# A change to a kernel

A Trainium2 kernel in raw Bass. Each change is traced through the code before it is run; then its result is given, and at the end why.

## The inputs

From the reference program:

~~~python
D_MODEL = 1024
BATCH = 1
SEQ = 512
DEPTH = 2
N_MIXERS = 2
N_A_LAYERS = (DEPTH + 1) // 2
N_B_LAYERS = DEPTH // 2
EPS = 1e-6
HG_HEADS = 6
HG_KDIM = 128
HG_VDIM = 128
HG_CHUNK = 64
HG_F = HG_HEADS * HG_KDIM
HG_V = HG_HEADS * HG_VDIM
MLA_HEADS = 6
MLA_Q_LORA = 384
MLA_KV_LORA = 256
MLA_NOPE = 128
MLA_ROPE = 64
MLA_QK = MLA_NOPE + MLA_ROPE
MLA_VDIM = 128
ROPE_THETA = 10000.0
Q_BLOCK = 128
MEM_LEN = 256
MEM_HEADS = 4
MEM_HDIM = 64
MEM_W = MEM_HEADS * MEM_HDIM
MIX_W = 768
OUT_W = MIX_W + MEM_W
HG_IN_W = 2 * HG_F + 2 * HG_V + MEM_W
MLA_IN_W = MLA_Q_LORA + MLA_KV_LORA + MLA_ROPE + MEM_W
D_FF = 2816
CONV_W = 3
DEPTH_2 = 1
CTX_LEN = 256
GRID_W = 64
W_CONV = 512
W_FNO = 512
N_FGROUPS = 4
N_HEADS = 8
HEAD_DIM = 64
W_ATTN = N_HEADS * HEAD_DIM
WIN_H = 8
WIN_W = 16
Q_BLOCK_W = 16
K_BLOCK_W = 2 * WIN_W
N_BRANCH = 3
NEG_INF = -1e30
D_IN = 4 * W_CONV + 2 * W_FNO + 4 * W_ATTN + N_BRANCH * D_MODEL
KV_LO = 4 * W_CONV + 2 * W_FNO + W_ATTN
def setup_inputs(seed=0):
    out = dict(first_inputs(seed))
    for name, value in second_inputs(seed + 1).items():
        if name != "x":
            out[name + "_2"] = value
    return out
def setup_inputs(seed=0):
    import zlib
    import numpy as np
    out = dict(_drawn_inputs(seed))
    spreads = {}
    factors = {'mix_norm_g': 3.416,
     'ffn_norm_g': 2.847,
     'mem_norm_g': 8.0,
     'mem_q_norm_g': 8.0,
     'mem_k_norm_g': 8.0,
     'conv_b': 2.941,
     'hg_lb_logits': 2.729,
     'hg_out_norm_g': 4.768,
     'mla_qa_norm_g': 8.0,
     'mla_kva_norm_g': 8.0,
     'mla_q_norm_g': 8.0,
     'mla_k_norm_g': 8.0,
     'ctx_2': 8.0,
     'c_ctx_2': 3.944,
     'norm_g_2': 5.454,
     'b_ada_2': 8.0,
     'b_in_2': 8.0,
     'b_conv_2': 64.0,
     'rpb_2': 200.0,
     'w_br_c_2': 2.769}
    for name, (base, spread) in spreads.items():
        noise = np.random.default_rng([zlib.crc32(name.encode()), seed]).standard_normal(out[name].shape)
        drawn = base * np.exp(spread * noise) if base else spread * noise
        out[name] = __import__('jax').numpy.asarray(drawn.astype(out[name].dtype))
    for name, factor in factors.items():
        out[name] = (out[name] * factor).astype(out[name].dtype)
    return out
~~~

## The kernel

This version passes the check below. Parts that the changes do not touch are left out, as marked.

~~~python
from contextlib import ExitStack
import numpy as np
import concourse.bass as bass
from concourse import mybir
from concourse.alu_op_type import AluOpType as ALU
F32, F32R, U32, I32 = mybir.dt.float32, mybir.dt.float32r, mybir.dt.uint32, mybir.dt.int32
ACT = mybir.ActivationFunctionType
AX = mybir.AxisListType.X
P, T, D, KC = 128, 512, 1024, 8
NMEM = 256
FF = 2816
FC = FF // P
HH = 6
SLOT = 2048
# ... lines 15 to 19 left out
S_M = S_Z0 + 6
# ... lines 21 to 70 left out
def build(nc, dr, out):
    KB = 1024
    base = 16512
    RAW, WHI, WLO, HR, XT, CONST, SCR, WORK = (base + KB * k for k in (0, 16, 32, 48, 80, 96, 106, 118))
    def at(name, off, shape, dt=F32):
        return nc.alloc_sbuf_tensor_at(name, shape, dt, offset=off)
    wraw = at("wraw", RAW, [P, 2, SLOT])
    whi = at("whi", WHI, [P, 2, SLOT], F32R)
    wlo = at("wlo", WLO, [P, 2, SLOT], F32R)
# ... lines 80 to 86 left out
    rstdn = at("rstdn", so + 176 * 4, [P, T])
# ... lines 88 to 91 left out
    sqacc, rstd = scr[:, 0, :], scr[:, 1, :]
    tb = [scr[:, 2, :], scr[:, 3, :]]
# ... lines 94 to 102 left out
    memT = w("memT", 60, [P, KC, NMEM])
    msq = w("msq", 68, [P, 3, NMEM])
    mtok = w("mtok", 76, [P, 2, D])
# ... lines 106 to 163 left out
    ps = nc.alloc_psum_tensor("ps", [P, 8, T], F32)
    def cc(name, a=0, n=None):
        return con[:, COFF[name] + a:COFF[name] + a + (n or dict(CON)[name])]
# ... lines 167 to 177 left out
    with ExitStack() as ctx:
# ... lines 179 to 181 left out
        hi_ready, lo_ready = sem("hi_ready"), sem("lo_ready")
# ... lines 183 to 186 left out
        tr, ev = sem("tr"), sem("ev")
        sq_ready, sq_added, sum_ready, rstd_ready = sem("sq_ready"), sem("sq_added"), sem("sum_ready"), sem("rstd_ready")
        msq_ready, msq_added = sem("msq_ready"), sem("msq_added")
# ... lines 190 to 192 left out
        ch_act, ch_dve = sem("ch_act"), sem("ch_dve")
# ... lines 194 to 258 left out
        def _(sp):
# ... lines 260 to 262 left out
            def load(s, src):
                if s >= 2:
                    sp.wait_ge(lo_ready, s - 1)
                wd = src.shape[1]
                sp.dma_start(wraw[:, s % 2, 0:wd], src).then_inc(raw_ready[s % 2], 16)
            def load_many(s0, n, dram):
# ... lines 269 to 273 left out
                with sp.Fori(0, (n - i0) // 2) as i:
                    for u in range(2):
                        s = s0 + i0 + u
                        src = dram[bass.ds(2 * i + (i0 + u), 1), :, :].rearrange("a p n -> (a p) n")
                        sp.wait_ge(lo_ready, 2 * i + (s - 1))
                        sp.dma_start(wraw[:, s % 2, 0:wd], src).then_inc(raw_ready[s % 2], 16)
# ... lines 280 to 283 left out
            with sp.Fori(0, (S_O0 - 3) // 2) as i:
                for u in range(2):
                    src = dr["w0"][bass.ds(2 * i + (2 + u), 1), :, :].rearrange("a p n -> (a p) n")
                    sp.wait_ge(lo_ready, 2 * i + (1 + u))
                    sp.dma_start(wraw[:, u, :], src).then_inc(raw_ready[u], 16)
# ... lines 289 to 303 left out
        def _(pe):
# ... lines 305 to 311 left out
            def wv(par, cols, width=256, off=0, n=P):
                return lambda a, k: (whi, wlo)[a][:, par, k * cols + off:k * cols + off + n]
            def hv_(k0=0):
                return lambda a, k: (hh, hl)[a][:, k0 + k, :]
            def first_slot(S, q, ready=split_done, act=None, order=range(8)):
                x = act or hv_()
                pe.wait_ge(lo_ready, S + 1)
# ... lines 319 to 326 left out
            def raw_slot(S, nx, n, free):
                pe.wait_ge(emptied, free)
                first_slot(S, 8 * nx, nx_lo)
                norm_sum(n)
            def slot_loop(S, n, body, lead=1, q=None, early=False, raw=None):
# ... lines 332 to 334 left out
                if raw is not None:
                    raw_slot(S, *raw)
                    pe.wait_ge(emptied, S)
                    pe.wait_ge(lo_ready, S + 2)
                    body((S + 1) % 2).then_inc(used, 1)
                    i0 = 2
                elif q is not None:
                    first_slot(S, q)
                    if not i0:
                        pe.wait_ge(lo_ready, S + 2)
                        body((S + 1) % 2).then_inc(used, 1)
                        i0 = 2
                elif i0:
                    pe.wait_ge(lo_ready, S + 1)
# ... lines 349 to 352 left out
                if m == 1:
                    for u in range(2):
                        s = S + i0 + u
                        pe.wait_ge(emptied, max(s - lead, S - 1 if early else S))
                        pe.wait_ge(lo_ready, s + 1)
                        body(s % 2).then_inc(used, 1)
                    return
                with pe.Fori(0, m) as i:
                    for u in range(2):
                        s = S + i0 + u
                        pe.wait_ge(emptied, 2 * i + (s - lead))
                        pe.wait_ge(lo_ready, 2 * i + (s + 1))
# ... lines 365 to 370 left out
            def ada_slot(a):
                if a >= 4:
                    pe.wait_ge(ada_row, a // 2 - 1)
                pe.wait_ge(ada_in[a % 3], 16 * (a // 3 + 1))
                for k in range(8):
                    g = 32 * (k % 4)
                    last = mm(ps[g:g + 32, 6 + a // 2 % 2, a % 2 * 256:a % 2 * 256 + 256], cspad[:, k, :],
                              ada[:, a % 3, k * 256:(k + 1) * 256], start=(k < 4), stop=(k >= 4))
                last.then_inc(ada_used, 1)
            pe.wait_ge(c_in, 16)
            for n in range(8):
                if n % 2 == 0:
                    pe.wait_ge(x_in[n // 2], 16)
                if n >= 2:
                    pe.wait_ge(ev, n - 1)
                for tt in range(4):
                    last = nc.tensor.transpose(ps[:, 4 + n % 2, tt * P:(tt + 1) * P], xtok[:, tt, n * P:(n + 1) * P], cc("ident"))
                last.then_inc(tr, 1)
            def norm_sum(n):
                pe.wait_ge(sq_added, 8 * n + 7)
                mm(ps[:, 7, :], cc("ones"), sqacc, start=True, stop=False)
                pe.wait_ge(sq_ready, 8 * n + 8)
                mm(ps[:, 7, :], cc("ones"), tb[1], start=False, stop=True).then_inc(sum_ready, 1)
            def out_slots(S, q, early=False, act=None, order=range(8)):
                x = act or hv_()
                def body(par):
                    return plain(par, x)
                pe.wait_ge(emptied, S - 1 if early else S)
                first_slot(S, q, act=x, order=order)
# ... lines 400 to 402 left out
                pe.wait_ge(lo_ready, s + 1)
# ... lines 404 to 416 left out
            def out_rest(S, order, ready, q, act):
                pe.wait_ge(lo_ready, S + 2)
# ... lines 419 to 422 left out
                pe.wait_ge(lo_ready, S + 3)
                plain(S % 2, act).then_inc(used, 1)
                pe.wait_ge(emptied, S + 2)
                pe.wait_ge(lo_ready, S + 4)
# ... lines 427 to 432 left out
            def mid_slot(s):
                if s > 1:
                    pe.wait_ge(emptied, s - 1)
                pe.wait_ge(lo_ready, s + 1)
                plain(s % 2).then_inc(used, 1)
            first_slot(S_Z0, 0, nx_lo)
# ... lines 439 to 444 stand in the diff
                pe.wait_ge(ev, 8 + n - 1)
                for j in range(4):
# ... lines 447 to 458 stand in the diff
            for a in range(7, 10):
                ada_slot(a)
            mid_slot(4)
            for a in range(10, 12):
                ada_slot(a)
            mid_slot(5)
            def ada_transposes(n0, n):
                for j in range(n0, n0 + n):
                    b, c = 4 + (j - n0) // 4, (j - n0) % 4 * P
                    last = nc.tensor.transpose(ps[:, b, c:c + P], arow[:, j // 2, j % 2 * P:j % 2 * P + P], cc("ident"))
# ... lines 469 to 471 left out
            def mem_proj(l):
                def act(a, k):
                    return (mh, ml)[a][l][:, k, :]
                s = S_M + 2 * l
                pe.wait_ge(split_done, Q_MEM + 8 * l + 8)
                pe.wait_ge(emptied, s - 1)
                pe.wait_ge(lo_ready, s + 1)
                for b in range(2):
                    last = three(ps[:, 2 * (s % 2), b * NMEM:(b + 1) * NMEM], wv(s % 2, 256, off=b * P), act, 8)
# ... lines 481 to 483 left out
                pe.wait_ge(lo_ready, s + 1)
                for mt in range(2):
                    last = three(ps[:, 2 * (s % 2), mt * NMEM:(mt + 1) * NMEM], wv(s % 2, 256, n=256),
                                 lambda a, k: act(a, k)[:, mt * P:(mt + 1) * P], 8, moving_w=True)
# ... lines 488 to 490 left out
            for tt in range(4):
                nc.tensor.transpose(ps[:, 6, tt:tt + 1], rstdn[0:1, tt * P:(tt + 1) * P], cc("ident")[0:1, 0:1])
# ... lines 493 to 515 left out
            for k in range(8):
# ... lines 517 to 535 left out
                if b == 0:
                    pe.wait_ge(emptied, s)
                    pe.wait_ge(lo_ready, s + 1)
# ... lines 539 to 544 left out
            def key_transposes(n):
                pe.wait_ge(lv_k, 13 + n // 3)
                if n >= 2:
                    pe.wait_ge((st_ta, st_td)[n % 2], n // 2)
                for c in range(3):
                    last = nc.tensor.transpose(ps[:, n % 2, c * P:(c + 1) * P], hk[:, n, c * P:(c + 1) * P], cc("ident"))
                last.then_inc(st_tr, 1)
            def key_values(n):
                pe.wait_ge((st_ta, st_td)[n % 2], n // 2 + 1)
                if n >= 2:
                    pe.wait_ge(st_s, n - 1)
                else:
                    pe.wait_ge(emptied, S_O0)
                for c in range(3):
                    last = mm(ps[:, 6 + n % 2, c * P:(c + 1) * P], hkT[:, n, c, :], hv[:, c, n * P:(n + 1) * P],
                              start=True, stop=True)
                last.then_inc(st_kv, 1)
# ... lines 562 to 572 left out
            def head_sum(h):
# ... lines 574 to 578 left out
                mm(ps[:, 4 + h % 2, :], cc("ones"), sqbuf(h), start=True, stop=True).then_inc(ho_sum, 1)
            def mem_scores(n):
                t = slice(n % 4 * P, n % 4 * P + P)
                for e in range(2):
                    r = slice(64 * e, 64 * e + 64)
                    last = mm(ps[:, e, 0:NMEM], qm0[r, n // 4, t], km0[r, n // 4, :], start=True, stop=True)
                last.then_inc(e_sc, 1)
            def mem_transposes(n):
                if n == 0:
                    pe.wait_ge(st_s, HH)
                else:
                    pe.wait_ge(e_pt, n)
                for e in range(2):
                    pe.wait_ge(e_pn, 2 * n + e + 1)
                    for c in range(2):
                        last = nc.tensor.transpose(ps[:, 6, (2 * e + c) * P:(2 * e + c + 1) * P], prm0[n % 2][:, e, c * P:(c + 1) * P], cc("ident"))
                last.then_inc(e_tp, 1)
            def mem_values(n):
# ... lines 597 to 600 left out
                for c in range(2):
                    for e in range(2):
                        h = 2 * (n // 4) + e
                        last = mm(ps[64 * e:64 * e + 64, 7, t], vm0[:, c, h * 64:(h + 1) * 64], ptm0[:, e, c, :],
# ... lines 605 to 615 stand in the diff
                if n < 5:
                    head_out(n + 1)
                if n < 6:
                    head_sum(n)
                else:
                    if n == 6:
                        pe.wait_ge(ho_u, 6)
                        pe.wait_ge(ho_sq, 6)
                        pe.wait_ge(lo_ready, S_O0 + 1)
# ... lines 625 to 634 left out
            def ffn(S_U, S_D, layer):
                slot_loop(S_U, 22, plain, raw=(2 * layer + 1, 2 * layer + 1, S_U - 1))
                pe.wait_ge(f_lo, 22 * layer + 11)
                with pe.Fori(0, 4) as i:
                    for n in range(2):
                        s = S_D + 2 * n
                        pe.wait_ge(emptied, 4 * i + (s - 2))
                        for hf in range(2):
                            pe.wait_ge(lo_ready, 4 * i + (s + hf + 1))
# ... lines 644 to 646 left out
                            for k in range(11):
                                for m, (a, b) in enumerate(((0, 0), (0, 1), (1, 0))):
                                    last = mm(ps[:, 4 + n, :], (whi, wlo)[a][:, par, k * P:(k + 1) * P],
# ... lines 650 to 655 left out
            pe.wait_ge(lo_ready, S_Z1 + 2)
# ... lines 657 to 660 left out
            pe.wait_ge(lo_ready, S_Z1 + 3)
# ... lines 662 to 664 left out
            pe.wait_ge(lo_ready, s + 1)
            for b in range(2):
                last = three(ps[:, 2 * (s % 2) + b, :], wv(s % 2, 256, off=b * P), hv_(), 8)
                if b == 0:
                    hn_sums(H_C1, [whole("ones")] * 3)
            last.then_inc(used, 1)
            def job(pr, k):
# ... lines 672 to 684 left out
                if k < 3:
                    if k == 0:
                        pe.wait_ge(lo_ready, s + 1)
# ... lines 688 to 691 left out
                elif k < 5:
                    if k == 3:
                        pe.wait_ge(lo_ready, s + 2)
# ... lines 695 to 706 left out
                elif k == 8:
                    pe.wait_ge(m_sq, 5 * pr + 5)
                    for g, x in enumerate((0, 1, 3, 4)):
                        mm(ps[32 * g:32 * g + 32, bank, :], cc("ones", 0, 32), sqt[:, x, :], start=True, stop=False)
                    for g in range(4):
                        r = slice(64 * g, 64 * g + 64) if g < 2 else slice(0, 64)
                        last = mm(ps[32 * g:32 * g + 32, bank, :], con[r, COFF["ones"]:COFF["ones"] + 32], (sqt[r, 2, :], sqk[r, :])[g // 2],
                                  start=False, stop=True)
                elif k == 9:
                    pe.wait_ge(m_rs, pr + 1)
                    for x in range(4):
                        last = nc.tensor.transpose(ps[:, bank, x * P:(x + 1) * P], rstd4[:, x * P:(x + 1) * P], cc("ident"))
                else:
                    g = k - 8
                    last = mm(ps[:, bank, :], con[32 * g:32 * g + 1, COFF["ones"]:COFF["ones"] + P], rstd4[32 * g:32 * g + 1, :],
# ... lines 722 to 724 left out
            def step_scores(n):
                if n < 8:
                    hp, t = n // 4, slice(n % 4 * P, n % 4 * P + P)
                    for e in range(2):
                        r = slice(64 * e, 64 * e + 64)
                        last = mm(ps[:, e, 0:NMEM], z1[r, hp, t], km1[r, hp, :], start=True, stop=True)
# ... lines 731 to 768 left out
                last = nc.tensor.transpose(ps[:, 7, tt:tt + 1], rstd2[0:1, tt * P:(tt + 1) * P], cc("ident")[0:1, 0:1])
# ... lines 770 to 773 left out
            for n in range(21):
# ... lines 775 to 783 left out
                            last = nc.tensor.transpose(ps[:, 4 + e, c * P:(c + 1) * P], prm[(n - 1) % 2][:, e, c * P:(c + 1) * P], cc("ident"))
                        last.then_inc(g_tp, 1)
                if n >= 17:
                    if n == 17:
                        pe.wait_ge(m_ev, taken(2, 11))
                        pe.wait_ge(lo_ready, S_O1 + 1)
# ... lines 790 to 803 left out
            def ctx_tr(n):
                if n >= 2:
                    pe.wait_ge(ev, 12 + n - 1)
                for j in range(4):
                    k, mt = 2 * n + j // 2, j % 2
                    last = nc.tensor.transpose(ps[:, 4 + n % 2, j * P:(j + 1) * P], ctok[:, mt, k * P:(k + 1) * P], cc("ident"))
# ... lines 810 to 816 left out
            pe.wait_ge(lo_ready, S_QKV + 3)
            pe.wait_ge(emptied, S_QKV + 1)
            plain(S_QKV % 2).then_inc(used, 1)
            pe.wait_ge(msq_added, 16)
            mm(ps[:, 6, 0:NMEM], cc("ones"), csq[:, 2, :], start=True, stop=True).then_inc(sum_ready, 1)
# ... lines 822 to 827 left out
            for s in (S_QKV + 3, S_QKV + 4):
                pe.wait_ge(emptied, s - 1)
                pe.wait_ge(lo_ready, s + 1)
                plain(s % 2)
                kv_ctx(s % 2).then_inc(used, 1)
            for u in range(2):
                s = S_QKV + 5 + u
                pe.wait_ge(emptied, s - 1)
                pe.wait_ge(lo_ready, s + 1)
                kv_ctx(s % 2).then_inc(ctx_used, 1)
                plain(s % 2).then_inc(used, 1)
                for j in (2 * u, 2 * u + 1):
                    pe.wait_ge(vt_c, j + 1)
                    for q in range(3):
# ... lines 842 to 844 left out
                        for i in range(4 if q < 2 else 2):
                            src = vtmp[:, j % 2, (4 * q + i) * P:(4 * q + i + 1) * P] if q < 2 else wvc[:, j, i * P:(i + 1) * P]
                            last = nc.tensor.transpose(ps[:, 6 + n % 2, i * P:(i + 1) * P], src, cc("ident"))
# ... lines 848 to 870 left out
            for n in range(17):
# ... lines 872 to 875 left out
                if n:
                    for e in range(2):
# ... lines 878 to 881 left out
                        for c in range(4):
                            last = nc.tensor.transpose(ps[:, 6 + e, c * P:(c + 1) * P], pr2[:, e, c * P:(c + 1) * P], cc("ident"))
                        last.then_inc(w_tp, 1)
                if n < 16:
                    s, m = W_FILL + n // 4, n // 2
                    if n % 4 == 0:
                        pe.wait_ge(lo_ready, s + 1)
# ... lines 889 to 903 left out
            pe.wait_ge(lo_ready, S_GC + 4)
            pe.wait_ge(emptied, S_GC + 3)
            plain((S_GC + 3) % 2).then_inc(used, 1)
            def branch(S, q, xh, xl):
                pe.wait_ge(split_done, q + 4)
                for s in (S, S + 1):
                    pe.wait_ge(emptied, S)
                    pe.wait_ge(lo_ready, s + 1)
# ... lines 912 to 943 left out
            norm_sum(5)
            for k in range(8):
# ... lines 946 to 948 left out
                for tt in range(4):
                    last = nc.tensor.transpose(ps[:, k % 2, tt * P:(tt + 1) * P], yT[:, k, tt * P:(tt + 1) * P], cc("ident"))
                last.then_inc(y_tr, 1)
        @block.gpsimd
        def _(pool):
            def lo(s, i=None, wd=SLOT):
                n = s + 1 if i is None else 2 * i + (s + 1)
                pool.wait_ge(hi_ready, n)
                nc.gpsimd.tensor_tensor(wlo[:, s % 2, 0:wd], wraw[:, s % 2, 0:wd], whi[:, s % 2, 0:wd].bitcast(F32),
                                        ALU.subtract).then_inc(lo_ready, 1)
            def lo_many(s0, n, wd=SLOT):
                if n % 2:
                    lo(s0, wd=wd)
                s0 += n % 2
                if n < 2:
                    return
                with pool.Fori(0, n // 2) as i:
# ... lines 966 to 972 stand in the diff
                h = 1 << k - 1
                for hf in range(2):
                    n = 2 * k + hf - 2
# ... lines 976 to 985 left out
            lo_many(S_O0 + 1, S_D0 - S_O0 - 1)
            lo_many(S_D0, 16, DSLOT)
            lo_many(S_Z1, 4)
# ... lines 989 to 1015 left out
            lo_many(S_O1 + 1, S_D1 - S_O1 - 1)
            lo_many(S_D1, 16, DSLOT)
            lo_many(S_QKV, 8)
# ... lines 1019 to 1037 left out
            lo_many(S_GC + 5, NS - S_GC - 5)
        @block.scalar
        def _(act):
# ... lines 1041 to 1045 left out
            def load_ada(a):
                if a >= 3:
                    act.wait_ge(ada_used, a - 2)
                act.dma_start(ada[:, a % 3, :], dr["wada"][a]).then_inc(ada_in[a % 3], 16)
            def conv(s, i=None, step=2):
# ... lines 1051 to 1058 left out
                A(whi[:, s % 2, 0:wd], wraw[:, s % 2, 0:wd], ACT.Copy).then_inc(hi_ready, 1)
            def conv_upto(n):
                while state["conv"] <= min(n, NS - 1):
                    conv(state["conv"])
                    state["conv"] += 1
            def hi(dst, src=None, wd=T):
                q = state["q"]
                act.wait_ge(t_ready, q + 1)
                A(dst, (src if src is not None else tb[q % 2])[:, 0:wd], ACT.Copy).then_inc(thi_ready, 1)
# ... lines 1068 to 1070 left out
            def squares(n, wait, ks=range(8)):
                for k in ks:
# ... lines 1073 to 1076 left out
                    A(tb[k % 2], xT[:, k, :], ACT.Square).then_inc(sq_ready, 1)
            def rnorm(i, src, dst, scale, eps):
                act.wait_ge(sum_ready, i + 1)
                link(A(dst, src, ACT.Ln, bias=eps, scale=scale))
                A(dst, dst, ACT.Exp, scale=-0.5).then_inc(rstd_ready, 1)
# ... lines 1082 to 1086 left out
            def x_chunk(k):
                act.wait_ge(ev, k + 1)
# ... lines 1089 to 1093 left out
            act.dma_start(mtok[:], dr["mem"].rearrange("a (t p) d -> p (a t) d", p=P)).then_inc(m_in, 16)
            for a in range(3):
                load_ada(a)
            for k in range(4, 8):
                x_chunk(k)
# ... lines 1099 to 1113 stand in the diff
            load_ada(6)
            conv_upto(4)
            for a in range(7, 10):
                load_ada(a)
            conv_upto(5)
            load_ada(10)
            load_ada(11)
            for l in range(2):
# ... lines 1122 to 1128 stand in the diff
                    if wait:
                        wait()
                    if i >= 2:
                        act.wait_ge(hn_mm, i - 1)
# ... lines 1133 to 1139 left out
            for l in range(2):
                conv_upto(S_M + 2 * l + 2)
                hn_sq_(H_KM + l, [(lambda: act.wait_ge(emptied, S_M + 2 * l + 1), (km0, km1)[l][:].rearrange("p a b -> p (a b)"))])
                conv_upto(S_M + 2 * l + 3)
            for l in range(2):
                hn_ln(H_KM + l, 1.0 / 64, cc("e1"))
# ... lines 1146 to 1160 left out
            def query_root(j):
                b = ps[:, 4 + j, :]
                act.wait_ge(hn_mm, HN_AT[H_QM0 + j + 1])
                link(A(b, b, ACT.Ln, bias=cc("e64"), scale=1.0))
                A(b, b, ACT.Exp, scale=-0.5).then_inc(hn_rstd, 1)
# ... lines 1166 to 1175 left out
                A(oh0[:, 6 + hp, :], ps[:, 7, :], ACT.Copy).then_inc(y_hi, 1)
            keys_by_token(0)
            act.wait_ge(emptied, S_O0)
            A(hgate[:, 4:6, :], hgate[:, 4:6, :], ACT.Silu).then_inc(g_act, 1)
# ... lines 1180 to 1187 stand in the diff
                    act.wait_ge(e_mx, n + 1)
                    if n >= 2:
                        act.wait_ge(e_tp, n - 1)
                    for e in range(2):
                        c = 2 * (n % 2) + e
                        A(prm0[n % 2][:, e, :], ps[:, e, 0:NMEM], ACT.Exp, bias=nmx[:, c:c + 1],
# ... lines 1194 to 1198 left out
                if n < 5:
                    head_square(n + 1)
                b = ps[:, 4 + n % 2, :]
                if n < 6:
# ... lines 1203 to 1209 stand in the diff
                conv_upto(S + 1)
                conv_upto(S + 2)
                for j in range(4):
                    conv_upto(S + j + 1)
                    for k in (2 * j, 2 * j + 1):
# ... lines 1215 to 1222 left out
                        A(tb[k % 2], xT[:, k, :], ACT.Square).then_inc(sq_ready, 1)
# ... lines 1224 to 1226 left out
            rnorm(2, ps[:, 7, :], rstdn[:], 1.0 / D, cc("e1"))
            def ffn_up(S, layer):
# ... lines 1229 to 1231 left out
                act.wait_ge(hi_ready, S + 2)
# ... lines 1233 to 1250 left out
            def ffn_down(S, n, g=None):
                for k in range(8):
# ... lines 1253 to 1259 left out
                    A(tb[k % 2], xT[:, k, :], ACT.Square).then_inc(sq_ready, 1)
# ... lines 1261 to 1266 left out
            rnorm(3, ps[:, 7, :], rstdn[:], 1.0 / D, cc("e1"))
            act.wait_ge(hi_ready, S_Z1 + 2)
# ... lines 1269 to 1296 left out
            hn_ln(H_C1, 1.0 / 384, cc("e1"))
# ... lines 1298 to 1303 left out
            hn_ln(H_C1 + 1, 1.0 / 256, cc("e1"))
# ... lines 1305 to 1380 left out
            def ctx_squares(half):
                for n in range(4 * half, 4 * half + 4):
                    act.wait_ge(ev, 12 + n // 2 + 1)
                    act.wait_ge(msq_added, 8 + n - 1)
# ... lines 1385 to 1392 left out
            for k in range(8):
                hi(ch[:, k, :], wd=NMEM)
# ... lines 1395 to 1480 left out
            rnorm(7, ps[:, 7, :], rstd, 1.0 / D, cc("e1"))
# ... lines 1482 to 1485 left out
        def _(dve):
            V = nc.vector
            TT, TS, STT = V.tensor_tensor, V.tensor_scalar, V.scalar_tensor_tensor
            link = Chain(dve, ch_dve)
            state = {"q": 0, "pend": None}
            def flush():
# ... lines 1492 to 1495 left out
                TT(dl, src, dh.bitcast(F32), ALU.subtract).then_inc(split_done, 1)
                state["pend"] = None
            def split(emit, dh, dl, src=None, wd=T):
                q = state["q"]
                t = (src if src is not None else tb[q % 2])[:, 0:wd]
# ... lines 1501 to 1506 left out
            def add_sq(n, k):
# ... lines 1508 to 1512 left out
                elif k:
                    dve.wait_ge(sq_added, i)
                    TT(sqacc, sqacc, tb[k % 2], ALU.add).then_inc(sq_added, 1)
                else:
                    V.tensor_copy(sqacc, tb[k % 2]).then_inc(sq_added, 1)
            def add_msq(buf, n, k):
                i = 8 * n + k
                dve.wait_ge(msq_ready, i + 1)
                if k:
                    dve.wait_ge(msq_added, i)
                    TT(buf[:, 2, :], buf[:, 2, :], buf[:, k % 2, :], ALU.add).then_inc(msq_added, 1)
                else:
                    V.tensor_copy(buf[:, 2, :], buf[:, k % 2, :]).then_inc(msq_added, 1)
            def lo_x(nx, g, k):
# ... lines 1527 to 1538 stand in the diff
                dve.wait_ge(used, s + 1)
            def bank(s, b):
                return ps[:, 2 * (s % 2) + b, :]
            def copy(dst, src):
# ... lines 1543 to 1548 left out
            def take_z0(s):
                j = s - S_Z0 if s < S_M else s - S_Z0B + 6
                empty(s)
                if 6 <= j < 9:
                    for q in range(2):
                        for a in range(2):
                            last = TS(hv[:, 2 * q + a, (j - 6) * 256:(j - 5) * 256], bank(s, q)[:, 256 * a:256 * a + 256],
                                      rtok[:, 2 * q + a:2 * q + a + 1], None, ALU.mult)
                else:
                    dst, n = (hq, 0) if j < 3 else (hk, 6) if j < 6 else (qm0, 18) if j < 10 else (hgate, 20)
                    for b in range(2):
                        last = TT(dst[:, 2 * j + b - n, :], bank(s, b) if j < 6 else ps[:, 6 + b, :], rstdn[:], ALU.mult)
                last.then_inc(emptied, 1)
            def ada_rows(r):
                dve.wait_ge(ada_used, 2 * r + 2)
                V.tensor_copy(arow[:, 2 * r:2 * r + 2, :].rearrange("p a b -> p (a b)"), ps[:, 6 + r % 2, :]).then_inc(ada_row, 1)
            def ada_groups(b0, n):
                dve.wait_ge(ada_t, b0 // 4 + 1)
                V.tensor_reduce(mod[:, 8 * b0:8 * b0 + 8 * n].rearrange("p (n c) -> p n c", c=2),
                                ps[:, 4:4 + n, :].rearrange("p b (n g r) -> p (b n) r g", g=4, r=32)[:, :, 0:2, :],
                                AX, ALU.add).then_inc(ada_sum, 1)
            for n in range(4):
                dve.wait_ge(tr, 8 + n + 1)
                V.tensor_copy(memT[:, 2 * n:2 * n + 2, :].rearrange("p a b -> p (a b)"), ps[:, 4 + n % 2, :]).then_inc(ev, 1)
            dve.wait_ge(rstd_ready, 1)
            take_z0(0)
            ada_rows(0)
            for k in range(8):
                add_msq(msq, 0, k)
            take_z0(1)
            ada_rows(1)
            take_z0(2)
            ada_rows(2)
            take_z0(3)
            ada_rows(3)
            ada_rows(4)
            take_z0(4)
            ada_rows(5)
# ... lines 1587 to 1598 stand in the diff
            link(TT(mod.rearrange("p (n c) -> p n c", c=2), mod.rearrange("p (n c) -> p n c", c=2),
                    vv("bada", 0, 24).unsqueeze(2).to_broadcast([P, 24, 2]), ALU.add))
            TS(gsc, mod[:, 16:32], 1.0, None, ALU.add).then_inc(mod_ready, 1)
            dve.wait_ge(mod_ready, 1)
            link(TT(gsc.rearrange("p (n c) -> p n c", c=2), gsc.rearrange("p (n c) -> p n c", c=2),
                    vv("ng2", 0, 8).unsqueeze(2).to_broadcast([P, 8, 2]), ALU.mult))
            for l in range(2):
                s = S_M + 2 * l
                empty(s)
                V.tensor_copy((km0, km1)[l][:].rearrange("p a b -> p (a b)"), bank(s, 0)).then_inc(emptied, 1)
                empty(s + 1)
                V.tensor_copy((vm0, vm1)[l][:].rearrange("p a b -> p (a b)"), bank(s + 1, 0)).then_inc(emptied, 1)
# ... lines 1611 to 1613 left out
            l3 = vv("lb", 0, 18).rearrange("p (r h) -> p r h", h=HH)
            mxl, e3, sl = lbx[:, 18:24], lbx[:, 0:18].rearrange("p (r h) -> p r h", h=HH), lbt
            link(TT(mxl, l3[:, 0, :], l3[:, 1, :], ALU.max))
            link(TT(mxl, mxl, l3[:, 2, :], ALU.max))
            TT(e3, l3, mxl.unsqueeze(1).to_broadcast([P, 3, HH]), ALU.subtract).then_inc(g_dve, 1)
            take_z0(S_Z0B)
# ... lines 1620 to 1622 left out
            link(V.reciprocal(sl, sl))
# ... lines 1624 to 1626 left out
            for h in range(HH):
# ... lines 1628 to 1631 left out
            take_z0(S_Z0B + 1)
            take_z0(S_Z0B + 2)
            SC = float(P) ** -0.5
            dve.wait_ge(g_act, 3)
            for k in range(8):
                for hf in range(2):
                    dve.wait_ge(lv_mm, 2 * k + hf + 1)
                    if k == 0:
                        for h in range(3 * hf, 3 * hf + 3):
                            last = STT(out=hA[:, h, :].rearrange("p (c t) -> p c t", t=P), in0=ps[:, h, :].rearrange("p (c t) -> p c t", t=P),
                                       scalar=SC, in1=cc("ident").unsqueeze(1).to_broadcast([P, 4, P]), op0=ALU.mult, op1=ALU.mult)
# ... lines 1643 to 1655 left out
                    V.copy_predicated(dst, msk.unsqueeze(1).to_broadcast([P, 12, n, h]), src).then_inc(lv_cp, 1)
                if k % 2:
                    take_z0(S_Z0B + 3 + k // 2)
            dve.wait_ge(lv_t, 14)
            link(V.tensor_copy(chunk_decay.rearrange("p (h c) -> p h c", c=4), hb[:].rearrange("p h (c t) -> p h c t", t=P)[:, :, :, P - 1]))
            def keys_by_token(n):
                dve.wait_ge(st_tr, n + 1)
                V.tensor_copy(hkT[:, n, 0:3, :], ps[:, n % 2, 0:3 * P].rearrange("p (c k) -> p c k", k=P)).then_inc(st_td, 1)
            def states(n):
                dve.wait_ge(st_kv, n + 1)
                for c in range(3):
                    kvp = ps[:, 6 + n % 2, c * P:(c + 1) * P]
                    if c == 0:
                        ins = copy(hS[:, 0, n, :], kvp)
                    else:
                        ins = STT(out=hS[:, c, n, :], in0=hS[:, c - 1, n, :], scalar=chunk_decay[:, n * 4 + c:n * 4 + c + 1], in1=kvp,
                                  op0=ALU.mult, op1=ALU.add)
                    if c < 2:
                        link(ins)
                ins.then_inc(st_s, 1)
            def query_norm(j):
                dve.wait_ge(hn_rstd, H_QM0 + j + 1)
                STT(out=qm0[:, j, :], in0=qm0[:, j, :], scalar=vv("mq0"), in1=ps[:, 4 + j, :], op0=ALU.mult, op1=ALU.mult).then_inc(hn_done, 1)
            def gated(h):
                dve.wait_ge(ho_mm, h + 1)
                if h in (0, 4):
                    dve.wait_ge(g_act, 4 + h // 4)
                if h >= 2:
                    dve.wait_ge(y_t, h - 1)
                dve.wait_ge(ho_sq, h + 1)
                TT(tb[h % 2], ps[:, 2 + h % 2, :], hgate[:, h, :], ALU.mult).then_inc(ho_u, 1)
            def head_norm(h):
# ... lines 1688 to 1690 left out
                STT(out=b, in0=tb[h % 2], scalar=vv("hgo"), in1=b, op0=ALU.mult, op1=ALU.mult).then_inc(y_t, 1)
            def low(k, bank_, n):
                dve.wait_ge(y_hi, n + 1)
                TT(ol0[:, k, :], ps[:, bank_, :], oh0[:, k, :].bitcast(F32), ALU.subtract).then_inc(y_lo, 1)
            keys_by_token(1)
            states(0)
# ... lines 1697 to 1714 stand in the diff
                    dve.wait_ge(e_ex, 2 * n + 2)
                    link(V.reciprocal(rc[:, c:c + 2], sm[:, c:c + 2]))
                    for e in range(2):
                        x = prm0[n % 2][:, e, :]
# ... lines 1719 to 1735 stand in the diff
                dve.wait_ge(sq_ready, sq_count[s])
                dve.wait_ge(raw_ready[s % 2], 16 * (s // 2 + 1))
                V.tensor_copy(whi[:, s % 2, :], wraw[:, s % 2, :]).then_inc(hi_ready, 1)
# ... lines 1739 to 1767 left out
            def ffn_up(S, layer):
                cw = VOFF[f"cw{layer}"]
                b0 = 22 * layer
                dve.wait_ge(rstd_ready, 2 * layer + 3)
                with dve.Fori(0, 11) as i:
                    for u in range(2):
# ... lines 1774 to 1779 left out
                        TT(pa, pa, rstdn[:], ALU.mult).then_inc(f_sc, 1)
                        TT(pb, pb, rstdn[:], ALU.mult).then_inc(f_sc, 1)
# ... lines 1782 to 1797 left out
                        TT(gl[:].rearrange("p c t -> p (c t)")[:, sl_], a,
                           gh[:].rearrange("p c t -> p (c t)")[:, sl_].bitcast(F32), ALU.subtract).then_inc(f_lo, 1)
# ... lines 1800 to 1816 left out
            link(V.tensor_copy(rtmp[:, 0, :], posi[:]))
# ... lines 1818 to 1829 left out
            def lat_lo(c):
                dve.wait_ge(nl_hi, c - 1)
                STT(out=ll[:, c - 2, :], in0=z1[:, c, :], scalar=vv("qa", c - 2) if c < 5 else vv("kva", c - 5),
                    in1=lh[:, c - 2, :].bitcast(F32), op0=ALU.mult, op1=ALU.subtract).then_inc(nl_lo, 1)
            dve.wait_ge(rstd_ready, 4)
            for s in range(S_Z1, S_UQ):
                empty(s)
                for b in range(2):
                    last = TT(z1[:, 2 * (s - S_Z1) + b, :], bank(s, b), rstdn[:], ALU.mult)
# ... lines 1839 to 1844 left out
            def job(pr, k):
# ... lines 1846 to 1866 left out
                elif k == 9:
                    q = 8 * pr
                    V.tensor_copy(rqt[:, q:q + 8].rearrange("p (i e) -> p i e", e=2),
# ... lines 1870 to 1890 left out
            V.tensor_copy(identr[:], cc("ident"))
# ... lines 1892 to 1896 left out
            for n in range(20):
                wd, c = chunks(n) * P, 2 * (n % 2)
                dve.wait_ge(g_sc, n + 1)
                if n < 8:
                    V.tensor_reduce(nmx[:, c:c + 2], ps[:, 0:2, 0:wd], AX, ALU.max, negate=True).then_inc(g_mx, 1)
# ... lines 1902 to 1915 left out
                if n == 0:
                    dve.wait_ge(tok_mm, 1)
                    V.tensor_copy(rtok, ps[:, 7, 0:4]).then_inc(tok_ready, 1)
# ... lines 1919 to 1931 left out
            def norm_mod(i, src, rs, K, c, dh, dl, wd):
                dve.wait_ge(rstd_ready, i)
# ... lines 1934 to 1940 left out
            def ctx_in_half(half):
                for n in (2 * half, 2 * half + 1):
                    dve.wait_ge(tr, 12 + n + 1)
                    V.tensor_copy(ctxT[:, 2 * n:2 * n + 2, :].rearrange("p a b -> p (a b)"), ps[:, 4 + n % 2, :]).then_inc(ev, 1)
# ... lines 1945 to 1994 left out
            def take_o(p):
                cb, hp = p // 4, p % 4
                dve.wait_ge(w_pv, p + 1)
                V.tensor_copy(wq[:, hp, cb * P:(cb + 1) * P], ps[:, 3, 0:P]).then_inc(w_o, 1)
            for n in range(18):
# ... lines 2000 to 2003 left out
                if n < 16:
                    dve.wait_ge(w_sc, n + 1)
                    for e in range(2):
# ... lines 2007 to 2010 left out
                        V.tensor_reduce(nmx[:, u % 4:u % 4 + 1], ps[:, 4 + e, :], AX, ALU.max, negate=True).then_inc(w_mx, 1)
# ... lines 2012 to 2117 left out
            dve.wait_ge(rstd_ready, 8)
# ... lines 2119 to 2219 left out
~~~

## The check

Each version is built for the chip and then run in the instruction-level simulator with its race detector on. The run must end, and the outputs must be finite and agree with the reference within bounds. A version can fail by a data race, a semaphore race, a deadlock, NaN or inf, wrong values, a read of memory that it has not written, or a refusal by the build. The simulator fills memory that was never written with NaN and refuses most reads of bytes that still belong to an earlier tile.

## Change 1, to the kernel above

~~~diff
--- before.py
+++ after.py
@@ -439,6 +439,7 @@
             pe.wait_ge(ada_cs, 1)
             for a in range(2):
                 ada_slot(a)
+            mid_slot(1)
             norm_sum(0)
             pe.wait_ge(m_in, 16)
             for n in range(4):
@@ -447,12 +448,11 @@
                     k, mt = 2 * n + j // 2, j % 2
                     last = nc.tensor.transpose(ps[:, 4 + n % 2, j * P:(j + 1) * P], mtok[:, mt, k * P:(k + 1) * P], cc("ident"))
                 last.then_inc(tr, 1)
-            mid_slot(1)
-            pe.wait_ge(msq_added, 8)
-            mm(ps[:, 4, 0:NMEM], cc("ones"), msq[:, 2, :], start=True, stop=True).then_inc(sum_ready, 1)
             for a in range(2, 4):
                 ada_slot(a)
             mid_slot(2)
+            pe.wait_ge(msq_added, 8)
+            mm(ps[:, 4, 0:NMEM], cc("ones"), msq[:, 2, :], start=True, stop=True).then_inc(sum_ready, 1)
             for a in range(4, 7):
                 ada_slot(a)
             mid_slot(3)
@@ -605,11 +605,15 @@
                                   start=(c == 0), stop=(c == 1))
                 last.then_inc(e_pv, 1)
             key_transposes(0)
-            for n in range(HH):
-                if n + 1 < HH:
-                    key_transposes(n + 1)
+            for n in range(3):
+                key_transposes(n + 1)
                 key_values(n)
+            key_transposes(4)
             head_out(0)
+            key_values(3)
+            key_transposes(5)
+            key_values(4)
+            key_values(5)
             pe.wait_ge(hn_done, H_QM0 + 2)
             mem_scores(0)
             for n in range(9):
@@ -966,7 +970,7 @@
                     for u in range(2):
                         lo(s0 + u, i, wd)
             nc.gpsimd.memset(cspad[:], 0.0).then_inc(cs_zero, 1)
-            lo_many(0, S_M + 4)
+            lo_many(2, S_M + 2)
             for s in range(S_Z0B, S_Z0B + 5):
                 lo(s)
             for k in range(1, 8):
@@ -1099,15 +1103,15 @@
             act.wait_ge(k_in, 16)
             conv_upto(1)
             squares(0, lambda k: None)
+            conv_upto(2)
+            load_ada(3)
+            load_ada(4)
             rnorm(0, ps[:, 7, :], rstdn[:], 1.0 / D, cc("e1"))
-            conv_upto(2)
             for n in range(8):
                 act.wait_ge(ev, 8 + n // 2 + 1)
                 if n >= 2:
                     act.wait_ge(msq_added, n - 1)
                 A(msq[:, n % 2, :], memT[:, n, :], ACT.Square).then_inc(msq_ready, 1)
-            load_ada(3)
-            load_ada(4)
             conv_upto(3)
             rnorm(1, ps[:, 4, 0:NMEM], msq[:, 2, :], 1.0 / D, cc("e1"))
             load_ada(5)
@@ -1122,7 +1126,8 @@
                 conv_upto(5 + l)
                 for k in range(8):
                     hi(mh[l][:, k, :], wd=NMEM)
-            conv_upto(7)
+                    if l == 1 and k == 1:
+                        conv_upto(7)
             def hn_sq_(r, tiles):
                 for j, (wait, x) in enumerate(tiles):
                     i = HN_AT[r] + j
@@ -1180,8 +1185,8 @@
             nc.scalar.preload_act_table_set("natural_log_exp_and_others")
             keys_by_token(2)
             query_root(0)
+            query_root(1)
             keys_by_token(4)
-            query_root(1)
             head_square(0)
             for n in range(9):
                 if n < 8:
@@ -1203,7 +1208,7 @@
                     act.wait_ge(ho_sum, n + 1)
                     link(A(b, b, ACT.Ln, bias=cc("e1"), scale=1.0 / P))
                     A(b, b, ACT.Exp, scale=-0.5).then_inc(ho_rs, 1)
-                if n == 4:
+                if n == 5:
                     conv_upto(S_O0 + 1)
             mem_hi(1)
             def out_proj(S, n, g=None):
@@ -1527,12 +1532,18 @@
                 dve.wait_ge(nx_hi, 8 * nx + k + 1)
                 STT(out=hl[:, k, :], in0=xT[:, k, :], scalar=vv(g, k), in1=hh[:, k, :].bitcast(F32),
                     op0=ALU.mult, op1=ALU.subtract).then_inc(nx_lo, 1)
+            def lo_w(s):
+                dve.wait_ge(hi_ready, s + 1)
+                TT(wlo[:, s, :], wraw[:, s, :], whi[:, s, :].bitcast(F32), ALU.subtract).then_inc(lo_ready, 1)
             for n in range(8):
                 dve.wait_ge(tr, n + 1)
                 V.tensor_copy(xT[:, n, :], ps[:, 4 + n % 2, :]).then_inc(ev, 1)
+                if n == 1:
+                    lo_w(0)
                 if n >= 1:
                     lo_x(0, "mix0", n - 1)
             lo_x(0, "mix0", 7)
+            lo_w(1)
             for n in range(8):
                 add_sq(0, n)
             def empty(s):
@@ -1587,12 +1598,12 @@
             dve.wait_ge(rstd_ready, 2)
             for l in range(2):
                 for k in range(8):
+                    if l == 1 and k == 4:
+                        take_z0(5)
                     split(lambda t: STT(out=t, in0=memT[:, k, :], scalar=vv(f"mem{l}", k), in1=msq[:, 2, :],
                                         op0=ALU.mult, op1=ALU.mult), mh[l][:, k, :], ml[l][:, k, :], wd=NMEM)
                 flush()
-                if l == 0:
-                    take_z0(5)
-                    ada_groups(0, 4)
+            ada_groups(0, 4)
             ada_groups(4, 2)
             link(V.tensor_copy(rtok, ps[:, 6, 0:4]))
             dve.wait_ge(ada_sum, 2)
@@ -1697,18 +1708,19 @@
             keys_by_token(3)
             states(1)
             keys_by_token(5)
+            query_norm(0)
+            query_norm(1)
             states(2)
-            query_norm(0)
             states(3)
-            query_norm(1)
+            gated(0)
             states(4)
-            states(5)
-            gated(0)
             for n in range(9):
                 if n < 8:
                     c = 2 * (n % 2)
                     dve.wait_ge(e_sc, n + 1)
                     V.tensor_reduce(nmx[:, c:c + 2], ps[:, 0:2, 0:NMEM], AX, ALU.max, negate=True).then_inc(e_mx, 1)
+                if n == 0:
+                    states(5)
                 if 1 <= n < 7:
                     head_norm(n - 1)
                 if n < 8:
@@ -1719,17 +1731,18 @@
                         TS(x, x, rc[:, c + e:c + e + 1], None, ALU.mult).then_inc(e_pn, 1)
                 if n < 5:
                     gated(n + 1)
-                if 1 <= n < 6:
-                    low(n - 1, 4 + (n - 1) % 2, n - 1)
                 if n == 5:
+                    low(4, 4, 4)
                     low(6, 7, 5)
-                if n == 6:
-                    low(5, 5, 6)
                 if n:
                     dve.wait_ge(e_tp, n)
                     if n >= 2:
                         dve.wait_ge(e_pv, n - 1)
                     V.tensor_copy(ptm0[:].rearrange("p e c t -> p (e c t)"), ps[:, 6, :]).then_inc(e_pt, 1)
+                if 1 <= n < 5:
+                    low(n - 1, 4 + (n - 1) % 2, n - 1)
+                if n == 6:
+                    low(5, 5, 6)
             low(7, 7, 7)
             def round_slot(s):
                 dve.wait_ge(used, s - 1)
~~~

### Trace

1. The diff, in order.
- PE: `mid_slot(1)` (banks 2, 3) moves before `norm_sum(0)` (bank 7). The `msq_added` wait and the msq sum (bank 4) move behind `ada_slot(2)`, `ada_slot(3)` and `mid_slot(2)`.
- PE: `head_out(0)` moves between key steps; `key_transposes` uses banks 0, 1 and `key_values` banks 6, 7.
- Pool: `lo_many(0, S_M + 4)` becomes `lo_many(2, S_M + 2)`.
- ScalarE: `conv_upto(2)`, `load_ada(3)` and `load_ada(4)` come before `rnorm(0, ...)`.
- ScalarE: `conv_upto(7)` goes into the second `hi` loop; `query_root(1)` precedes `keys_by_token(4)`; `conv_upto(S_O0 + 1)` runs at n == 5.
- DVE: the new `lo_w` takes slots 0 and 1 (`wlo`, `lo_ready`).
- DVE: `take_z0(5)` goes inside the split loop and `ada_groups(0, 4)` after it.
- DVE: `query_norm`, `gated(0)`, `states(5)` and `low` move.

2. Does `mid_slot(1)` run safely before `norm_sum(0)`? For s = 1 its only wait is `lo_ready` >= 2. Its matmuls go to banks 2 and 3, while slot 0 went to banks 0 and 1, and neither pair is bank 7. The supplier is `lo_w(1)` on DVE, which waits `hi_ready` >= 2 from `conv_upto(1)`. ScalarE issues that before `squares(0, ...)`, and `lo_w(1)` itself needs no sum. No cycle forms here.

3. Which waits went away with the moved msq sum? In the old order PE ran `norm_sum(0)`, four mem transposes, `mid_slot(1)`, `pe.wait_ge(msq_added, 8)`, the msq sum, then `ada_slot(2)`. `msq_added` reaches 8 only after eight msq squares, and ScalarE issued those after `rnorm(0, ps[:, 7, :], rstdn[:], ...)`. The old `ada_slot(2)` was therefore behind the end of the bank 7 read. In the new order that wait stands after `ada_slot(3)` and `mid_slot(2)`.

4. Where does `ada_slot(2)` write? `ps[g:g + 32, 6 + a // 2 % 2, a % 2 * 256:...]` with a = 2 gives bank 6 + 1 = 7, columns 0 to 255. Since g takes 0, 32, 64 and 96, all four quadrants are written. a = 3 gives bank 7, columns 256 to 511. `norm_sum(0)` writes `ps[:, 7, :]` and raises `sum_ready` to 1. ScalarE then does `act.wait_ge(sum_ready, 1)` and reads all of bank 7 with `ACT.Ln`. Reader and new writer share both bank and bytes.

5. Does any remaining wait put `ada_slot(2)` after that Ln?
- `if a >= 4` skips the `ada_row` wait for a = 2.
- `ada_in[2]` >= 16 comes from `load_ada(2)`, issued before `x_chunk(4)`.
- `m_in` >= 16 comes from a load issued earlier still.
- The mem transposes wait `ev` >= 8 + n - 1, at most 10 at n = 3. DVE raises `ev` to 10 after its second memT copy, which waits only `tr`. Ahead of it on DVE are `lo_x`, `lo_w` and `add_sq`, fed by chunk copies, conversions and squares, all issued on ScalarE before `rnorm(0)`.
- The first DVE wait on the root, `dve.wait_ge(rstd_ready, 1)`, stands after all four memT copies.

None of these depends on the Ln.

6. Could `ada_slot(3)` be held? a % 3 = 0, so it waits `ada_in[0]` >= 32 from `load_ada(3)`. That load now precedes `rnorm(0)` in the ScalarE queue and waits only `ada_used` >= 1. It gives no order either, and `ada_slot(2)` comes first anyway. `mid_slot(2)` does wait `emptied` >= 1, which depends on `rstd_ready`, but it is issued after both ada slots.

7. Does hardware queue order help? TensorE and ScalarE have separate streams and only semaphores order them. The Trainium skill's PSUM page says a TensorE write and a ScalarE access to one bank and quadrant at once is a collision, and that the chip does not arbitrate. PE order puts `norm_sum(0)` before `ada_slot(2)`, but says nothing of the consumer. Sixteen transposes may often give the Ln time to finish, yet no ordering edge exists for a race detector.

8. Do two producers of `lo_ready` clash? Pool's first step, `lo(2)`, waits `hi_ready` >= 3, so it follows `conv(2)`, which now comes after `squares(0, ...)` on ScalarE. If the squares wait on `sq_added` for their two `tb` buffers (lines 1073 to 1076, left out), that reaches `add_sq`, which DVE issues after `lo_w(1)`. The counts fit: slots 0 and 1 give 2, and `lo_many(2, ...)` continues with 3. With the buffer waits omitted from the print, this question stays open in form, and no fault is shown.

9. Can `lo_w(0)` at n == 1 hang? It needs `conv(0)` before ScalarE demands `ev` >= 3. Lines 1089 to 1093, which could hold that conversion, are left out. The printed lines do not settle it.

10. Does the delayed msq sum deadlock? `load_ada(5)` follows `rnorm(1)`, needing `sum_ready` 2. PE reaches that sum after ada slots 2 and 3, whose loads are already issued, and `mid_slot(2)`, whose `emptied` 1 comes from `take_z0(0)` after `rnorm(0)`. DVE then supplies `add_msq` without needing slot 5. The chain ends.

11. The later key order: `key_values(5)` waits `st_s` >= 4, met by `states(0)` to `states(3)`, all before `gated(0)`. `gated(0)` waits `ho_mm` >= 1, and PE issues `head_out(0)` before `key_values(3)`. `states(5)` after the first max still precedes DVE's `e_tp` wait, so `mem_transposes(0)` gets `st_s` = 6. The `head_out` body is left out. The printed waits show no cycle.

12. Weighing. The certain finding is the lost order between ScalarE's Ln of bank 7 in `rnorm(0)` and `ada_slot(2)`'s write of bank 7. It lies near the start of the kernel and holds on every schedule as a missing edge. The possible hang at `lo_w(0)` rests on unseen lines and ranks lower. The forecast is a data race on PSUM bank 7.

Verdict before the run: it fails with a data race (chance of passing: 6 in 100).

### Result

The version failed with a data race.

~~~text
PsumBankConflict: PSUM bank conflict (core 0): PE WRITE(ps) and the earlier Activation READ(ps) both use PSUM bank 7, partitions 0-31, and nothing orders them: the earlier instruction is Activation instruction #30 and engine PE is only synchronized with Activation instructions through #26.
Prior Instruction I-7264 : ACT Activation wait:S[sum_ready]>=1 out=[dt.float32@rstdn_58_set:[[512, 128], [1, 512]]] in=[dt.float32@ps_set+3584:[[4096, 128], [1, 512]], dt.float32@con_55_set+257:[[1222, 128], [1, 1]], 0.0009765625, 0] func=ActivationFunctionType.Ln  update:S[ch_act]++1
Current Instruction I-571 :  PE Matmult wait:S[ada_in2]>=16 out=[dt.float32@ps_set+3584:[[4096, 32], [1, 256]]] in=[dt.float32@ada_63_set+4096:[[6144, 128], [1, 256]], dt.float32@cspad_65_set:[[256, 128], [1, 32]]] start_tensor_calc=True stop_tensor_calc=False tile_size=(128, 32) tile_position=(0, 0) 
~~~

## Trying a fix

Steps 4 and 5 found it: the PE write I-571, held only by `ada_in2` >= 16, is `ada_slot(2)`, and Activation #30 (I-7264) is the bank 7 `Ln`. PE is synchronized through #26 only. PE must wait for `rstd_ready` >= 1 before `ada_slot(2)`; the moved sum can stay.

~~~diff
--- before.py
+++ after.py
@@ -449,4 +449,5 @@
                     last = nc.tensor.transpose(ps[:, 4 + n % 2, j * P:(j + 1) * P], mtok[:, mt, k * P:(k + 1) * P], cc("ident"))
                 last.then_inc(tr, 1)
+            pe.wait_ge(rstd_ready, 1)
             for a in range(2, 4):
                 ada_slot(a)
~~~

The `Exp` that raises `rstd_ready` follows the linked `Ln`, so the wait covers the bank 7 read. No cycle shows: `rnorm(0)` needs `norm_sum(0)`, and `load_ada(4)` needs `ada_used` 2, both issued earlier on PE. The second `rstd_ready` increment follows the later msq sum, so it comes after this wait. The main risk is a second fault in the reordered head and `low` steps, whose bodies are partly left out. Chance of passing: 77 in 100.

The patched version passed the check.

The run confirms that the added wait removes the conflict and that no hang or second fault shows; it was not run on a chip. The patch cures the fault. It gives up overlap of `ada_slot(2)` and `ada_slot(3)` with the root, the `Exp` included. Returning the `msq_added` wait ahead of them would also mend it, but takes back a moved line. "held only by" is too strong: `ada_in2` >= 16 is the wait that the message prints on I-571, but PE had also passed earlier waits, the `ev` waits among them. None of them depends on the `Ln`.

## Why change 1 failed

The deciding rule, from the Trainium skill's PSUM page, is that two engines on one bank and quadrant must be ordered. Before the change, `pe.wait_ge(msq_added, 8)` stood ahead of `ada_slot(2)` and gave that order: DVE starts `add_msq` only after `dve.wait_ge(rstd_ready, 1)`. By that page a chip does not arbitrate, so an overlap gives an error and mostly wrong reads. How often the two would overlap on a chip was not measured.

The trace in hindsight. The forecast of the trace was right, and steps 4 and 5 decided it: same bank, and no PE wait that depends on the `Ln`.

Step 3 is false in "four mem transposes": there are four groups of four, sixteen, as step 7 says.

Recounted and sound: `ev` 10 at n = 3, `ada_in[0]` 32, `st_s` 4 for `key_values(5)`.

Steps 8, 9 and 11 left points open on omitted lines. The patched version keeps `lo_w`, Pool's start at slot 2 and the key order, and the check finds no hang or race there.

To carry over. When a wait is moved past instructions on the same engine, list every PSUM bank and quadrant that those instructions access. Check that the earlier accesses of other engines to the same bank and quadrant, reads and writes alike, are still ordered before them, including accesses that the wait covered only through a third engine.
